# A change to a kernel

A Trainium2 kernel in raw Bass. Each change is traced through the code before it is run; then its result is given, and at the end why.

## The inputs

From the reference program:

~~~python
D_MODEL = 1024
BATCH = 1
SEQ = 2048
DEPTH = 1
CHUNK = 64
N_META = 16
HEAD_DIM = 64
N_Q_HEADS = 16
N_KV_HEADS = 2
Q_PER_KV = N_Q_HEADS // N_KV_HEADS
ATTN_WIDTH = N_Q_HEADS * HEAD_DIM
KV_WIDTH = N_KV_HEADS * HEAD_DIM
WINDOW = 128
WINDOW_CHUNKS = WINDOW // CHUNK
ROT_DIM = HEAD_DIM // 4
ROPE_THETA = 500000.0
POOL_WINDOWS = (2, 4, 8, 16)
N_POOL_GROUPS = len(POOL_WINDOWS)
POOL_WIDTH = D_MODEL
POOL_GROUP_DIM = POOL_WIDTH // N_POOL_GROUPS
MIX_WIDTH = ATTN_WIDTH + POOL_WIDTH
SPLIT_SIZES = (ATTN_WIDTH, KV_WIDTH, KV_WIDTH, ATTN_WIDTH, POOL_WIDTH, POOL_WIDTH)
IN_WIDTH = sum(SPLIT_SIZES)
SPLIT_POINTS = tuple(int(s) for s in np.cumsum(SPLIT_SIZES)[:-1])
EPS = 1e-6
NEG_INF = -1e30
kernel_name = "hymba_swa_sink_pool_hybrid"
_drawn_inputs = setup_inputs
def setup_inputs(seed: int = 0) -> dict:
    key = jax.random.key(seed)
    ks = jax.random.split(key, 9)
    f32 = jnp.float32
    x = jax.random.normal(ks[0], (BATCH, SEQ, D_MODEL), f32)
    meta_tokens = jax.random.normal(ks[1], (N_META, D_MODEL), f32)
    norm_gain = 1.0 + 0.02 * jax.random.normal(ks[2], (DEPTH, D_MODEL), f32)
    w_in = jax.random.normal(ks[3], (DEPTH, D_MODEL, IN_WIDTH), f32) * (D_MODEL ** -0.5)
    attn_sinks = jax.random.normal(ks[4], (DEPTH, N_Q_HEADS), f32)
    w_pool = jax.random.normal(ks[5], (DEPTH, N_POOL_GROUPS, POOL_GROUP_DIM, POOL_GROUP_DIM), f32) * (POOL_GROUP_DIM ** -0.5)
    pool_scale = 1.0 + 0.1 * jax.random.normal(ks[6], (DEPTH, POOL_WIDTH), f32)
    w_out = jax.random.normal(ks[7], (DEPTH, MIX_WIDTH, D_MODEL), f32) * (MIX_WIDTH ** -0.5)
    final_norm_gain = 1.0 + 0.02 * jax.random.normal(ks[8], (D_MODEL,), f32)
    return {"x": x, "meta_tokens": meta_tokens, "norm_gain": norm_gain, "w_in": w_in,
            "attn_sinks": attn_sinks, "w_pool": w_pool, "pool_scale": pool_scale,
            "w_out": w_out, "final_norm_gain": final_norm_gain}
def setup_inputs(seed=0):
    import zlib
    import numpy as np
    out = dict(_drawn_inputs(seed))
    spreads = {}
    factors = {'meta_tokens': 2.77, 'norm_gain': 5.472, 'attn_sinks': 8.0, 'final_norm_gain': 2.996}
    for name, (base, spread) in spreads.items():
        noise = np.random.default_rng([zlib.crc32(name.encode()), seed]).standard_normal(out[name].shape)
        drawn = base * np.exp(spread * noise) if base else spread * noise
        out[name] = jnp.asarray(drawn.astype(out[name].dtype))
    for name, factor in factors.items():
        out[name] = (out[name] * factor).astype(out[name].dtype)
    return out
~~~

## The kernel

This version passes the check below. Parts that the changes do not touch are left out, as marked.

~~~python
from contextlib import ExitStack
import numpy as np
import concourse.bass as bass
from concourse import mybir
F32 = mybir.dt.float32
F32R = mybir.dt.float32r
ACT = mybir.ActivationFunctionType
ALU = mybir.AluOpType
AXX = mybir.AxisListType.X
P = 128
D = 1024
KT = D // P
SEQ = 2048
META = 16
CH = 64
HD = 64
HALVES = 2
TOK = SEQ // HALVES
NTT = TOK // P
NCH = TOK // CH
TB = 512
NTB = TOK // TB
HT = 8
PT = 8
NG = 4
KEYS = META + 2 * CH
KPITCH = KEYS + META
# ... lines 28 to 34 stand in the diff
GROUP_BLOCKS = 6
B_BLOCKS = NG * GROUP_BLOCKS
C_STEPS = HT + PT
TG = 2
# ... lines 39 to 43 left out
def build(nc, x, meta, wa, wb, wp, wo, gain_n, gain_f, consts, ident_d, rot, rot_meta, out):
    ctx = ExitStack()
    with ctx:
# ... lines 47 to 49 left out
        def at(offset, name, shape, dt=F32):
            return nc.alloc_sbuf_tensor_at(name, shape, dt, offset=offset)
        def place(name, shape, dt=F32):
            size = 4 * int(np.prod(shape[1:]))
            offset = cursor[0]
            cursor[0] += (size + 31) // 32 * 32
            return at(offset, name, shape, dt), offset
        zh, zh_at = place("zh", [P, NTT, KT, P], F32R)
        zl, zl_at = place("zl", [P, NTT, KT, P], F32R)
        rows_in = [at(offset + 4 * TPG * D, name, [P, TPG, D]) for name, offset in (("rows0", zh_at), ("rows1", zl_at))]
        gates, g_at = place("gates", [P, HT, TOK])
# ... lines 61 to 63 left out
        qk, qk_at = place("qk", [P, NCH, 1 + HT, CH])
        gates = at(g_at, "gates_all", [P, HT + PT, TOK])
        wraw, _ = place("wraw", [P, 2, 1024])
        wsplit, _ = place("wsplit", [P, 2, 2, 1024], F32R)
        plh, pool_at = place("plh", [P, 2, TOK], F32R)
        pll, _ = place("pll", [P, 2, TOK], F32R)
# ... lines 70 to 74 left out
        r_at = cursor[0]
        pth, pth_at = place("pth", [P, 2, TB], F32R)
        ptl, _ = place("ptl", [P, 2, TB], F32R)
        probs = at(pth_at, "probs", [P, 4, 2 * KEYS])
# ... lines 79 to 88 stand in the diff
        assert cursor[0] <= r_at + 4 * 4096
        xr = at(r_at, "xr", [P, 4, D])
        cursor[0] = r_at + 4 * 4096
        ubuf, u_at = place("ubuf", [P, PRE + TOK])
        rotsrc = at(u_at, "rotsrc", [P, TOK])
        gsh = at(u_at, "gsh", [P, 2, TB], F32R)
        wsum, wsum_at = place("wsum", [P, META + TOK])
# ... lines 96 to 103 stand in the diff
        ident, _ = place("ident", [P, P])
        halo, _ = place("halo", [P, PT, META])
        zm, _ = place("zm", [P, KT, 2, META], F32R)
        cst, _ = place("cst", [P, 32])
        rotm, _ = place("rotm", [P, 2, META])
        stat, _ = place("stat", [P, 72])
        small, _ = place("small", [P, 16])
        assert cursor[0] <= 229344, cursor[0]
        sinks, pscale = cst[:, 10:18], cst[:, 18:26]
        wh, wl = wsplit[:, :, 0, :], wsplit[:, :, 1, :]
        mx, negm, sarg, esink = (stat[:, 8 * i:8 * i + 8] for i in range(4))
        den, dsum, rden, pgate = (stat[:, 8 * i:8 * i + 8] for i in range(4, 8))
# ... lines 116 to 119 left out
        ps = ctx.enter_context(nc.psum_tensor("ps", [P, 8, TB], F32))
        OB, SPARE, PB = 4, 5, (6, 7)
        def sem(name):
            return ctx.enter_context(nc.semaphore(name))
        ident_in = sem("ident_in")
        const_in = sem("const_in")
        meta_in = sem("meta_in")
        gn_first, gn_in = sem("gn_first"), sem("gn_in")
        gf_in = sem("gf_in")
        rot_tab = sem("rot_tab")
        x_first = [sem(f"x_first{i}") for i in range(4)]
        x_in = [sem(f"x_in{i}") for i in range(4)]
        res_in = sem("res_in")
        w_in = [sem(f"w_in{i}") for i in range(2)]
        out_last = sem("out_last")
        out_done = [sem(f"out_done{i}") for i in range(TG)]
        zm_step = sem("zm_step")
        z_ssq, z_std, z_rstd, z_norm, z_t, z_hi, z_lo = (sem("z_" + n) for n in ("ssq", "std", "rstd", "norm", "t", "hi", "lo"))
        w_hi, w_lo, c_used = sem("w_hi"), sem("w_lo"), sem("c_used")
        pb_done = [sem(f"pb_done{i}") for i in range(2)]
        pb_free = [sem(f"pb_free{i}") for i in range(2)]
        rot_in, rot_sw, rot_sin, rot_cos, rot_done = (sem("rot_" + n) for n in ("in", "sw", "sin", "cos", "done"))
        v_in, v_t, v_tok = sem("v_in"), sem("v_t"), sem("v_tok")
        vmm_r, vm_t, vm_hi, vm_done = sem("vmm_r"), sem("vm_t"), sem("vm_hi"), sem("vm_done")
        m_prod, m_sb, m_done, m_ev = sem("m_prod"), sem("m_sb"), sem("m_done"), sem("m_ev")
        km_sw, km_chain, km_done = sem("km_sw"), sem("km_chain"), sem("km_done")
        tanh_r = sem("tanh_r")
        s_done, s_mask, s_max, s_negm, s_sarg, s_exp = (sem("s_" + n) for n in ("done", "mask", "max", "negm", "sarg", "exp"))
# ... lines 148 to 154 stand in the diff
        c_done, h_add = sem("c_done"), sem("h_add")
        f_ssq, f_std, f_rstd, f_out = sem("f_ssq"), sem("f_std"), sem("f_rstd"), sem("f_out")
        zero_r = sem("zero_r")
        eps_r = sem("eps_r")
        psc_r = sem("psc_r")
# ... lines 160 to 164 left out
            return BLOCKS * h + A_TILES + B_BLOCKS + C_STEPS * tg + e
        def use_a(h, a):
            return USES * h + a
        def use_b(h, g, r):
# ... lines 169 to 174 stand in the diff
            return PB[0] if t == 3 else 2 * (t % 3)
        def slot_free(eng, h, pos):
            if isinstance(pos, int) and pos == 2:
                eng.wait_ge(pb_done[0], USES * h + 2)
            elif not isinstance(pos, int) or pos > 2:
                eng.wait_ge(pb_done[1], USES * h + pos - 1)
            elif h > 0:
                slot_free_c(eng, h - 1, TG, pos)
        def slot_free_c(eng, h, tg, e):
            if not isinstance(e, int) or e >= 2:
                eng.wait_ge(c_used, (TG * h + tg) * (C_STEPS - 1) + e - 1)
            elif tg == 0:
                eng.wait_ge(pb_done[1], USES * (h + 1) + e - 1)
            elif e == 0:
# ... lines 189 to 196 left out
        def _(sp):
# ... lines 198 to 224 left out
            for t in range(TPG):
                sp.wait_ge(f_out, NTT * (HALVES - 1) + TPG + t + 1)
                sp.dma_start(out[HALVES - 1, TPG + t], rows[1][:, t, :]).then_inc(out_last, 16)
            sp.wait_ge(out_last, 16 * TPG)
# ... lines 229 to 240 stand in the diff
                gp.dma_start(cos_t[:, :], rot[h, 0]).then_inc(rot_tab, 16)
                gp.dma_start(sin_t[:, :], rot[h, 1]).then_inc(rot_tab, 16)
            def store_rows(h, tg):
                with pool.Fori(0, TPG) as t:
                    pool.wait_ge(f_out, NTT * h + TPG * tg + t + 1)
                    gp.dma_start(out[h, TPG * tg + t], rows[tg][:, t, :]).then_inc(out_done[tg], 16)
            for h in range(HALVES):
                for t in range(4, NTT):
                    pool.wait_ge(z_t, NTT * h + t - 4 + 1)
                    gp.dma_start(xr[:, t - 4, :], x[h, t]).then_inc(x_in[t - 4], 16)
# ... lines 251 to 255 left out
                def times_cos(r):
                    settle(pool)
                    pool.wait_ge(rot_sw, r + 1)
                    gp.tensor_tensor(rotsrc[:, :], rotsrc[:, :], cos_t[:, :], ALU.mult).then_inc(rot_cos, 1)
                times_cos((1 + HT) * h)
                if h == 0:
                    pool.wait_ge(km_sw, 1)
                    gp.tensor_tensor(km[:, :], km[:, :], rotm[:, 0, :], ALU.mult).then_inc(km_chain, 1)
                    gp.tensor_tensor(kms[:, :], kms[:, :], rotm[:, 1, :], ALU.mult).then_inc(km_chain, 1)
                    pool.wait_ge(km_chain, 2)
                    gp.tensor_tensor(km[:, :], km[:, :], kms[:, :], ALU.add).then_inc(km_chain, 1)
# ... lines 267 to 279 stand in the diff
                    last.then_inc(vmm_r, 1)
                if h > 0:
                    store_rows(h - 1, TG - 1)
                with pool.Fori(0, HT) as j:
                    times_cos((1 + HT) * h + 1 + j)
                pool.wait_ge(rot_done, (1 + HT) * (h + 1))
                gp.memset(ubuf[:, 0:PRE - META], 0.0).then_inc(u_halo, 1)
                with pool.Fori(0, NCH // 2) as pair:
# ... lines 288 to 309 stand in the diff
                pool.wait_ge(vw_lo, NCH * (h + 1))
                pool.wait_ge(pb_done[1], USES * (h + 1))
                pool.wait_ge(o_done, NCH * (h + 1) + CREDIT)
                gp.dma_start(gainf[:, :], gain_f).then_inc(gf_in, 16)
                if h + 1 < HALVES:
                    gp.dma_start(gainn[:, :], gain_n).then_inc(gn_in, 16)
                    load_tables(h + 1)
                for tg in range(TG):
                    for t in range(TPG):
                        pool.wait_ge(c_used, (TG * h + tg) * (C_STEPS - 1) + 3 * t + 1)
                        gp.dma_start(rows_in[tg][:, t, :], x[h, TPG * tg + t]).then_inc(res_in, 16)
                        if tg == 0 and h + 1 < HALVES:
                            pool.wait_ge(c_used, (TG * h + tg) * (C_STEPS - 1) + 3 * t + 2)
                            gp.dma_start(xr[:, t, :], x[h + 1, t]).then_inc(x_in[t], 16)
                        if tg == 1:
                            pool.wait_ge(f_out, NTT * h + t + 1)
                            gp.dma_start(out[h, t], rows[0][:, t, :]).then_inc(out_done[0], 16)
                pool.wait_ge(c_used, (TG * h + 1) * (C_STEPS - 1) + HT + 1)
                gp.dma_start(gainf1[:, :], gain_f).then_inc(gf_in, 16)
# ... lines 329 to 331 left out
        def _(act):
            sc = nc.scalar
            def split_hi(h, pos, slot, size=1024):
# ... lines 335 to 341 left out
                sc.activation(wh[:, slot, 0:size], wraw[:, slot, 0:size], ACT.Copy).then_inc(w_hi, 1)
            def square(src, junk, acc):
                return sc.activation(junk, src, ACT.Square, scale=1.0 / 32.0, accum_out=acc)
            def z_head(h, t):
# ... lines 346 to 351 left out
                sc.activation(std[:, t % 4:t % 4 + 1], ssq[:, t % 4:t % 4 + 1], ACT.Sqrt, bias=epst).then_inc(z_std, 1)
            def z_tail(h, t):
                act.wait_ge(z_t, NTT * h + t + 1)
                sc.activation(zh[:, t, :, :].rearrange("p k t -> p (k t)"),
                              ps[:, z_bank(t):z_bank(t) + 2, :].rearrange("p b n -> p (b n)"), ACT.Copy).then_inc(z_hi, 1)
            def final_stats(h, t, spill=junk[:, :]):
# ... lines 358 to 361 left out
                sc.activation(f_sd[:, t % 4:t % 4 + 1], f_ss[:, t % 4:t % 4 + 1], ACT.Sqrt, bias=epst).then_inc(f_std, 1)
            def copy_meta(count):
                act.wait_ge(m_prod, count + 1)
                sc.activation(mprod[0:2 * META, :], ps[0:2 * META, SPARE, 0:2 * P], ACT.Copy).then_inc(m_sb, 1)
            for h in range(HALVES):
# ... lines 367 to 388 left out
                def copy_v(h, tb):
                    act.wait_ge(pb_done[1], use_a(h, 0) + tb + 1)
                    sc.activation(wsum[:, tb * TB:tb * TB + TB], ps[:, PB[1], :], ACT.Copy).then_inc(v_in, 1)
                def copy_k(h, tb):
                    act.wait_ge(pb_done[0], use_a(h, 0) + tb + 1)
                    sc.activation(rotsrc[:, tb * TB:tb * TB + TB], ps[:, (0, PB[0])[tb], :], ACT.Copy).then_inc(rot_in, 1)
# ... lines 395 to 400 left out
                if h == 0:
# ... lines 402 to 404 left out
                    sc.activation(f_sd[0:META, 0:1], f_ss[0:META, 0:1], ACT.Sqrt, bias=epst[0:META]).then_inc(zm_step, 1)
# ... lines 406 to 410 left out
                if h == 0:
                    act.wait_ge(zm_step, 5)
                    sc.activation(zm[:, :, 0, :], ps[:, SPARE, 0:KT * META].rearrange("p (k t) -> p k t", t=META), ACT.Copy).then_inc(zm_step, 1)
# ... lines 414 to 425 left out
                sc.activation(vtok[:, :, :].rearrange("p m f -> p (m f)"), ps[:, 0:2, :].rearrange("p b n -> p (b n)"), ACT.Copy).then_inc(v_tok, 1)
                if h == 0:
                    act.wait_ge(vm_t, 1)
                    sc.activation(vmeta[0:32, :], ps[0:32, SPARE, 0:P], ACT.Copy)
                    sc.activation(vmeta[32:64, :], ps[0:32, SPARE, 0:P], ACT.Copy).then_inc(vm_hi, 1)
                def tanh(use, tb):
                    act.wait_ge(pb_done[tb], use + 1)
                    sc.activation(wsum[:, tb * TB:tb * TB + TB], ps[:, PB[tb], :], ACT.Tanh, scale=0.5).then_inc(tanh_r, 1)
# ... lines 434 to 438 left out
                        tanh(use_a(h, 3 + 2 * j), tb)
                with act.Fori(0, NG) as g:
                    for sub in range(4):
# ... lines 442 to 457 stand in the diff
                            sc.activation(plh[:, sub - 1, :], wsum[:, META:META + TOK], ACT.Copy).then_inc(u_hi, 1)
                        def copy_out(tb):
                            if sub < 2:
# ... lines 461 to 463 left out
                                sc.activation(ubuf[:, PRE + tb * TB:PRE + tb * TB + TB], ps[:, PB[tb], :], ACT.Copy).then_inc(u_in, 1)
# ... lines 465 to 472 left out
                        lo_p, hi_p = slot * CH, slot * CH + CH
                        act.wait_ge(o_done, n + CREDIT)
                        sc.activation(vh[lo_p:hi_p, 0:4:3, :], vtok[lo_p:hi_p, 2 * g + sub // 2, :].rearrange("p (k d) -> p k d", k=2),
                                      ACT.Copy).then_inc(vw_hi, 1)
                        act.wait_ge(t_done, n + 1)
                        for kv in range(2):
                            sc.activation(pth[:, kv, :], ps[:, kv, :], ACT.Copy).then_inc(pt_hi, 1)
                        sc.activation(ptm[0:32, :], ps[0:32, 2, :], ACT.Copy).then_inc(pt_hi, 1)
                        sc.activation(ptm[64:96, :], ps[0:32, 2, :], ACT.Copy).then_inc(pt_hi, 1)
# ... lines 482 to 484 left out
                def gated_hi(tg, e, slot):
                    slot_free_c(act, h, tg, e)
                    sc.activation(gsh[:, slot, :], gates[:, e, tg * TB:tg * TB + TB], ACT.Copy).then_inc(gs_hi, 1)
                act.wait_ge(o_gate, NCH * h + NCH // TG + CREDIT)
                sc.activation(gsh[:, 0, :], gates[:, 0, 0:TB], ACT.Copy).then_inc(gs_hi, 1)
                act.wait_ge(o_gate, NCH * (h + 1) + CREDIT)
                act.wait_ge(pb_free[0], FREES * (h + 1) + CREDIT)
                act.wait_ge(pb_free[1], FREES * (h + 1) + CREDIT)
                for tg in range(TG):
# ... lines 494 to 498 left out
                    for e in range(peeled):
# ... lines 500 to 502 left out
                        elif tg > 0 and h + 1 < HALVES:
# ... lines 504 to 516 left out
        def _(dve):
# ... lines 518 to 556 left out
            for h in range(HALVES):
# ... lines 558 to 561 left out
                def swap(r):
# ... lines 563 to 566 left out
                    ve.tensor_tensor(swapped[:, :], swapped[:, :], sin_t[:, :], ALU.mult).then_inc(rot_sin, 1)
                def rotate(r, dst):
# ... lines 569 to 571 left out
                    ve.tensor_tensor(dst, rotsrc[:, :].rearrange("p (c t) -> p c t", t=CH),
                                     swapped[:, :].rearrange("p (c t) -> p c t", t=CH), ALU.add).then_inc(rot_done, 1)
                def meta_sum(dst, count):
                    dve.wait_ge(m_done, count + 1)
                    ve.tensor_reduce(dst, ps[:, SPARE, 2 * P:2 * P + 2 * META].rearrange("p (l t) -> p t l", l=2), AXX, ALU.add).then_inc(m_ev, 1)
                def silu(dst, use, count, tb):
                    dve.wait_ge(tanh_r, count)
                    ve.scalar_tensor_tensor(dst, wsum[:, tb * TB:tb * TB + TB], 1.0, ps[:, PB[tb], :], ALU.add, ALU.mult).then_inc(pb_free[tb], 1)
# ... lines 580 to 586 left out
                if h == 0:
# ... lines 588 to 590 left out
                    ve.scalar_tensor_tensor(meta_rows[:, :], meta_rows[:, :], f_rs[0:META, 0:1], gainn[0:META, :], ALU.mult, ALU.mult).then_inc(zm_step, 1)
                    dve.wait_ge(const_in, 32)
                    ve.tensor_scalar(pgate, pscale, 0.5, None, ALU.mult).then_inc(psc_r, 1)
                    ve.tensor_scalar(nsinks, sinks, -1.0, None, ALU.mult).then_inc(psc_r, 1)
                    dve.wait_ge(psc_r, 2)
                if h == 0:
                    dve.wait_ge(zm_step, 6)
                    ve.tensor_tensor(zm[:, :, 1, :], ps[:, SPARE, 0:KT * META].rearrange("p (k t) -> p k t", t=META), zm[:, :, 0, :].bitcast(F32), ALU.subtract).then_inc(zm_step, 1)
# ... lines 599 to 601 left out
                if h == 0:
                    meta_sum(km[:, :], 0)
                    dve.wait_ge(m_ev, 1)
                    ve.stream_shuffle(kms[:, :], km[:, :], SWAP).then_inc(km_sw, 1)
                rotate((1 + HT) * h, qk[:, :, 0, :])
# ... lines 607 to 611 left out
                if h == 0:
                    dve.wait_ge(vm_hi, 1)
                    ve.tensor_tensor(vmeta[64:96, :], ps[0:32, SPARE, 0:P], vmeta[0:32, :].bitcast(F32), ALU.subtract).then_inc(vm_done, 1)
                with dve.Fori(0, HT) as j:
# ... lines 616 to 618 left out
                    rotate((1 + HT) * h + 1 + j, qk[:, :, 1 + j, :])
                    if h > 0:
                        dve.wait_ge(out_done[1], 16 * TPG * h)
                    for tb in range(NTB):
                        silu(gates[:, j, tb * TB:tb * TB + TB], use_a(h, 3 + 2 * j), (2 * HT + 2 * PT) * h + 2 * j + tb + 1, tb)
# ... lines 624 to 634 stand in the diff
                        ve.tensor_reduce(mx, scores, AXX, ALU.max).then_inc(s_max, 1)
                        dve.wait_ge(s_max, n + 1)
                        ve.scalar_tensor_tensor(negm, mx, -SCALE, nsinks, ALU.mult, ALU.min).then_inc(s_negm, 1)
                        dve.wait_ge(s_negm, n + 1)
                        ve.tensor_tensor(sarg, negm, sinks, ALU.add).then_inc(s_sarg, 1)
                        if sub in (1, 2):
# ... lines 641 to 645 left out
                            ve.tensor_tensor_scan(wsum[:, :], ubuf[:, META:PRE + TOK], ubuf[:, bass.ds(META - (2 << g), META + TOK)], 0.0,
                                                  ALU.add, ALU.subtract).then_inc(u_sum, 1)
                            dve.wait_ge(u_sum, ut + 1)
                            ve.scalar_tensor_tensor(wsum[:, META:META + TOK], wsum[:, META:META + TOK], cst[:, bass.ds(2 + g, 1)],
                                                    ubuf[:, PRE:PRE + TOK], ALU.mult, ALU.subtract).then_inc(u_pool, 1)
                            if h == 0:
                                ve.tensor_copy(halo[:, 2 * g + sub - 1, :], ubuf[:, TOK + PRE - META:TOK + PRE]).then_inc(u_halo, 1)
# ... lines 653 to 659 stand in the diff
                            ve.tensor_tensor(dsum[:, heads], den[:, heads], esink[:, heads], ALU.add).then_inc(d_sum, 1)
# ... lines 661 to 667 stand in the diff
                        split_lo(block_b(h, g, sub + 1), (sub + 1) % 2, size_b(sub + 1))
                        def gate_tile(tb):
                            if sub >= 2:
                                silu(gates[:, HT + 2 * g + sub - 2, tb * TB:tb * TB + TB], None,
# ... lines 672 to 674 left out
                        lo_p, hi_p = slot * CH, slot * CH + CH
                        dve.wait_ge(vw_hi, n + 1)
                        ve.tensor_tensor(vl[lo_p:hi_p, 0:4:3, :], vtok[lo_p:hi_p, 2 * g + sub // 2, :].rearrange("p (k d) -> p k d", k=2),
                                         vh[lo_p:hi_p, 0:4:3, :].bitcast(F32), ALU.subtract).then_inc(vw_lo, 1)
                        if h == 0 and sub < 2:
                            meta_sum(ubuf[:, PRE - META:PRE], 2 + 2 * g + sub)
                        for kv in range(2):
                            dve.wait_ge(pt_hi, 4 * n + kv + 1)
                            ve.tensor_tensor(ptl[:, kv, :], ps[:, kv, :], pth[:, kv, :].bitcast(F32), ALU.subtract)
                        dve.wait_ge(pt_hi, 4 * n + 4)
                        ve.tensor_tensor(ptm[32:64, :], ps[0:32, 2, :], ptm[0:32, :].bitcast(F32), ALU.subtract).then_inc(pt_lo, 1)
                        gate_tile(1)
                        dve.wait_ge(o_done, n + 1 + CREDIT)
                        gslice = gates[:, 0:HT, bass.ds((4 * g + sub) * CH, CH)]
                        ve.scalar_tensor_tensor(gslice, ps[:, OB, :].rearrange("p (j t) -> p j t", t=CH), 0.5, gslice, ALU.mult, ALU.mult).then_inc(o_gate, 1)
                    split_lo(block_b(h, g, 5), 1, SMALL)
                    for dt in range(2):
                        if dt == 1:
                            split_lo(block_b(h, g, 6), 0)
                        for tb in range(NTB):
                            dve.wait_ge(pb_done[tb], use_b(h, g, 4 + dt) + 1)
                            gt = gates[:, HT + 2 * g + dt, tb * TB:tb * TB + TB]
                            ve.scalar_tensor_tensor(gt, ps[:, PB[tb], :], stat[:, bass.ds(56 + 2 * g + dt, 1)], gt, ALU.mult, ALU.mult).then_inc(pb_free[tb], 1)
                def gated_lo(tg, e, slot):
                    b = C_BLOCKS * h + C_STEPS * tg + e
                    dve.wait_ge(gs_hi, b + 1)
                    ve.tensor_tensor(gsl[:, slot, :], gates[:, e, tg * TB:tg * TB + TB], gsh[:, slot, :].bitcast(F32), ALU.subtract).then_inc(gs_lo, 1)
# ... lines 702 to 735 left out
        def _(pe):
            te = nc.tensor
            def rhs_z(z, tb, k):
                return z[:, tb * (TB // P):(tb + 1) * (TB // P), k, :]
            def project_k0():
                pe.wait_ge(w_hi, block_a(h, 0) + 1)
                for pair in range(2):
                    cols = slice(2 * P * pair, 2 * P * (pair + 1))
                    pe.wait_ge(z_hi, NTT * h + 2 * pair + 2)
                    for k in range(KT):
                        te.matmul(ps[:, 0, cols], wh[:, 0, k * P:k * P + P], zh[:, 2 * pair:2 * pair + 2, k, :], start=pair == 0 and k == 0, stop=False)
                pe.wait_ge(w_lo, block_a(h, 0) + 1)
                for k in range(KT):
                    te.matmul(ps[:, 0, :], wl[:, 0, k * P:k * P + P], rhs_z(zh, 0, k), start=False, stop=False)
                pe.wait_ge(z_lo, NTT * h + 4)
                for k in range(KT):
                    last = te.matmul(ps[:, 0, :], wh[:, 0, k * P:k * P + P], rhs_z(zl, 0, k), start=False, stop=k == KT - 1)
                last.then_inc(pb_done[0], 1)
            def project(slot, tb, k0, k1, bank=None):
                bank = tb if bank is None else bank
                for k in range(k0, k1):
                    w_h, w_l = wh[:, slot, k * P:k * P + P], wl[:, slot, k * P:k * P + P]
                    te.matmul(ps[:, PB[bank], :], w_h, rhs_z(zh, tb, k), start=k == 0, stop=False)
                    te.matmul(ps[:, PB[bank], :], w_h, rhs_z(zl, tb, k), start=False, stop=False)
                    last = te.matmul(ps[:, PB[bank], :], w_l, rhs_z(zh, tb, k), start=False, stop=k == KT - 1)
                if k1 == KT:
                    last.then_inc(pb_done[bank], 1)
                return last
            def project_meta(slot):
                for k in range(KT):
                    last = te.matmul(ps[0:2 * META, SPARE, 0:2 * P], zm[:, k, :, :].rearrange("p l t -> p (l t)"),
                                     wsplit[:, slot, :, k * P:k * P + P], start=k == 0, stop=k == KT - 1)
                last.then_inc(m_prod, 1)
            def turn_meta(count):
                pe.wait_ge(m_sb, count + 1)
                for l in range(2):
                    last = te.matmul(ps[:, SPARE, 2 * P:2 * P + 2 * META], mprod[0:2 * META, l * P:l * P + P],
                                     ident[0:2 * META, 0:2 * META], start=l == 0, stop=l == 1)
                last.then_inc(m_done, 1)
            def z_transpose(h, t):
# ... lines 776 to 778 left out
                elif t > 3:
                    pe.wait_ge(z_lo, NTT * h + t - 2)
                elif h > 0:
                    pe.wait_ge(h_add, NTT * h - TPG + t + 1)
                for k in range(KT):
                    last = te.transpose(ps[:, z_bank(t) + k // 4, (k % 4) * P:(k % 4) * P + P], xr[:, t % 4, k * P:k * P + P], ident[:, :])
                last.then_inc(z_t, 1)
# ... lines 786 to 792 stand in the diff
                    z_transpose(h, t)
                if h > 0:
                    pe.wait_ge(h_add, NTT * h)
                def tile_a(a, slot, bank_free):
# ... lines 797 to 810 left out
                if h == 0:
                    pe.wait_ge(zm_step, 4)
                    for k in range(KT):
                        last = te.transpose(ps[:, SPARE, k * META:k * META + META], meta_rows[:, k * P:k * P + P], ident[0:META, 0:META])
                    last.then_inc(zm_step, 1)
# ... lines 816 to 834 left out
                for m in range(NTT):
                    last = te.transpose(ps[:, m // 4, (m % 4) * P:(m % 4) * P + P], wsum[:, m * P:m * P + P], ident[:, :])
                last.then_inc(v_t, 1)
                if h == 0:
                    pe.wait_ge(vmm_r, 1)
                    te.transpose(ps[0:32, SPARE, 0:P], vmm[:, :], ident[:, :]).then_inc(vm_t, 1)
# ... lines 841 to 844 left out
                with pe.Fori(1, HT) as j:
                    tile_a(2 + 2 * j, 0, lambda tb: pe.wait_ge(pb_free[tb], FREES * h + j + CREDIT))
                    gate_tile(j)
                if h == 0:
                    pe.wait_ge(km_done, 1)
                    pe.wait_ge(vm_done, 1)
                with pe.Fori(0, NG) as g:
                    for sub in range(4):
                        n = NCH * h + 4 * g + sub
# ... lines 854 to 865 stand in the diff
                        def bank_free(tb):
                            if sub in (1, 2):
                                pe.wait_ge(u_in, 2 * (ut - 1) + tb + 1)
                            else:
                                pe.wait_ge(pb_free[tb], FREES * h + HT + 4 * g + sub // 3 + CREDIT)
                        bank_free(0)
                        project(slot, 0, 0, KT)
                        if h == 0 and sub < 2:
                            pe.wait_ge(m_ev, 2 + 2 * g + sub)
# ... lines 875 to 884 stand in the diff
                        last.then_inc(t_done, 1)
                        if h == 0 and sub < 2:
                            turn_meta(2 + 2 * g + sub)
# ... lines 888 to 890 left out
                        pe.wait_ge(o_gate, n + CREDIT)
                        ob = ps[:, OB, :]
                        for kv in range(2):
                            v_h = vh[:, 2 * kv:2 * kv + 2, :].rearrange("p a d -> p (a d)")
                            v_l = vl[:, 2 * kv:2 * kv + 2, :].rearrange("p a d -> p (a d)")
                            te.matmul(ob, v_h, pth[:, kv, :], start=kv == 0, stop=False)
                            te.matmul(ob, v_h, ptl[:, kv, :], start=False, stop=False)
                            te.matmul(ob, v_l, pth[:, kv, :], start=False, stop=False)
                        te.matmul(ob, vmeta[0:96, :], ptm[0:96, :], start=False, stop=True).then_inc(o_done, 1)
                    for dt in range(2):
                        pe.wait_ge(w_lo, block_b(h, g, 4 + dt) + 1)
                        pe.wait_ge(u_lo, PT * h + 2 * g + 2)
                        for tb in range(NTB):
                            pe.wait_ge(pb_free[tb], FREES * h + HT + 4 * g + 2 + dt + CREDIT)
                            mo = ps[:, PB[tb], :]
                            for ct in range(2):
                                m_h, m_l = wh[:, dt, ct * P:ct * P + P], wl[:, dt, ct * P:ct * P + P]
                                te.matmul(mo, m_h, plh[:, ct, tb * TB:tb * TB + TB], start=ct == 0, stop=False)
                                te.matmul(mo, m_h, pll[:, ct, tb * TB:tb * TB + TB], start=False, stop=False)
                                last = te.matmul(mo, m_l, plh[:, ct, tb * TB:tb * TB + TB], start=False, stop=ct == 1)
                            last.then_inc(pb_done[tb], 1)
                for tg in range(TG):
                    def step(e, slot, first=False, final=False, ts=range(TPG)):
# ... lines 914 to 918 left out
                        for t in ts:
                            if first and tg > 0:
                                pe.wait_ge(h_add, NTT * h + (tg - 1) * TPG + t + 1)
                            elif first and t == OB // 2:
                                pe.wait_ge(o_gate, NCH * (h + 1) + CREDIT)
                            elif first and t == PB[0] // 2:
                                for tb in range(NTB):
                                    pe.wait_ge(pb_free[tb], FREES * (h + 1) + CREDIT)
                            g_h, g_l = gsh[:, slot, t * P:t * P + P], gsl[:, slot, t * P:t * P + P]
                            for dh in range(2):
                                w_h, w_l = wh[:, slot, dh * TB:dh * TB + TB], wl[:, slot, dh * TB:dh * TB + TB]
                                co = ps[:, 2 * t + dh, :]
                                te.matmul(co, g_h, w_h, start=first, stop=False)
                                te.matmul(co, g_h, w_l, start=False, stop=False)
                                last = te.matmul(co, g_l, w_h, start=False, stop=final)
                            if final:
                                last.then_inc(c_done, 1)
                        if not final:
                            last.then_inc(c_used, 1)
# ... lines 938 to 949 left out
_INS = ["x", "meta", "wa", "wb", "wp", "wo", "gain_n", "gain_f", "consts", "ident", "rot", "rot_meta"]
def rotary_tables():
    half = HD // 4 // 2
    inv = (np.float32(500000.0) ** (-np.arange(half, dtype=np.float32) * np.float32(2.0 / (HD // 4)))).astype(np.float32)
    ang = np.arange(META + SEQ, dtype=np.float32)[None, :] * inv[:, None]
    cos, sin = np.cos(ang).astype(np.float32), np.sin(ang).astype(np.float32)
    c = np.ones((HD, META + SEQ), np.float32)
    s = np.zeros((HD, META + SEQ), np.float32)
    c[0:half], c[half:2 * half] = cos, cos
    s[0:half], s[half:2 * half] = -sin, sin
    return np.concatenate([c, c]), np.concatenate([s, s])
def kernel(x, meta_tokens, norm_gain, w_in, attn_sinks, w_pool, pool_scale, w_out, final_norm_gain):
# ... lines 962 to 964 left out
    pairs = [np.r_[j * HD:(j + 1) * HD, (HT + j) * HD:(HT + j + 1) * HD] for j in range(HT)]
# ... lines 966 to 983 left out
    consts = np.zeros((P, 32), np.float32)
    consts[:HD, 0] = 1.0
    consts[HD:, 1] = 1.0
    consts[:, 2:6] = [0.5, 0.25, 0.125, 0.0625]
    consts[:, 6] = -1e30
    sinks = np.asarray(attn_sinks)[0]
# ... lines 990 to 996 stand in the diff
    rot_meta = np.stack([cos[:, :META], sin[:, :META]], axis=1)
    arrays = {
        "x": np.asarray(x)[0].reshape(HALVES, NTT, P, D),
# ... lines 1000 to 1003 left out
        "consts": consts, "ident": np.eye(P, dtype=np.float32), "rot": rot, "rot_meta": rot_meta,
# ... lines 1005 to 1007 left out
    for name in _INS:
        a = np.ascontiguousarray(arrays[name])
        ins[f"in_{name}"] = a
        args.append(nc.dram_tensor(f"in_{name}", a.shape, mybir.dt.from_np(a.dtype), kind="ExternalInput").ap())
# ... lines 1012 to 1015 left out
~~~

## The check

Each version is built for the chip and then run in the instruction-level simulator with its race detector on. The run must end, and the outputs must be finite and agree with the reference within bounds. A version can fail by a data race, a semaphore race, a deadlock, NaN or inf, wrong values, a read of memory that it has not written, or a refusal by the build. The simulator fills memory that was never written with NaN and refuses most reads of bytes that still belong to an earlier tile.

## Change 1, to the kernel above

~~~diff
--- before.py
+++ after.py
@@ -28,7 +28,7 @@
 META0 = 2 * CH
 EPS = 1e-6
 SOFTMAX_STEPS = 3
-WARM = 20
+WARM = 36
 SCALE = HD ** -0.5
 PRE = 32
 A_TILES = 2 + 2 * HT
@@ -79,10 +79,8 @@
         ptm, _ = place("ptm", [P, TB], F32R)
         qh, _ = place("qh", [P, HT * CH], F32R)
         ql, _ = place("ql", [P, HT * CH], F32R)
-        kmask, _ = place("kmask", [P, 2, CH])
         km, _ = place("km", [P, META])
         kms, _ = place("kms", [P, META])
-        kmm, _ = place("kmm", [P, 2, META])
         vm, _ = place("vm", [P, META])
         vmm, _ = place("vmm", [P, 2 * META])
         mprod, _ = place("mprod", [P, 2 * P])
@@ -96,8 +94,8 @@
         gsl = at(wsum_at, "gsl", [P, 2, TB], F32R)
         vtok, vtok_at = place("vtok", [P, NTT, P])
         gainf = at(vtok_at, "gainf", [P, D])
-        kh, _ = place("kh", [P, 2, KPITCH], F32R)
-        kl, _ = place("kl", [P, 2, KPITCH], F32R)
+        kh, _ = place("kh", [P, KPITCH], F32R)
+        kl, _ = place("kl", [P, KPITCH], F32R)
         vh, _ = place("vh", [P, 4, HD], F32R)
         vl, _ = place("vl", [P, 4, HD], F32R)
         vmeta, _ = place("vmeta", [P, P], F32R)
@@ -148,7 +146,7 @@
         d_sum, d_rcp, p_ready, t_done = sem("d_sum"), sem("d_rcp"), sem("p_ready"), sem("t_done")
         pt_hi, pt_lo = sem("pt_hi"), sem("pt_lo")
         o_done, o_gate = sem("o_done"), sem("o_gate")
-        qs_hi, qs_lo, ks_m, ks_hi, qs_ready = sem("qs_hi"), sem("qs_lo"), sem("ks_m"), sem("ks_hi"), sem("qs_ready")
+        qs_hi, qs_lo, ks_hi, qs_ready = sem("qs_hi"), sem("qs_lo"), sem("ks_hi"), sem("qs_ready")
         vw_hi, vw_lo = sem("vw_hi"), sem("vw_lo")
         u_in, u_sum, u_pool, u_hi, u_lo, u_halo = (sem("u_" + n) for n in ("in", "sum", "pool", "hi", "lo", "halo"))
         gs_hi, gs_lo, gs_first = sem("gs_hi"), sem("gs_lo"), sem("gs_first")
@@ -169,6 +167,8 @@
             return USES * h + A_TILES + GROUP_BLOCKS * g + r
         LAST_BLOCK = BLOCKS * HALVES - 1
         CREDIT = 1
+        def score_tile(u, kv):
+            return ps[:, 2 * kv + u // 2, u % 2 * KEYS:u % 2 * KEYS + KEYS]
         def settle(eng):
             eng.wait_ge(const_in, 32)
         def z_bank(t):
@@ -229,12 +229,12 @@
         @block.gpsimd
         def _(pool):
             gp = nc.gpsimd
-            gp.memset(kh[:, :, :].bitcast(F32), 0.0).then_inc(zero_r, 1)
+            gp.memset(kh[:, :].bitcast(F32), 0.0).then_inc(zero_r, 1)
             gp.dma_start(ident[:, :], ident_d).then_inc(ident_in, 16)
             gp.dma_start(cst[:, :], consts).then_inc(const_in, 16)
             gp.dma_start(rotm[:, :, :], rot_meta).then_inc(const_in, 16)
             gp.dma_start(meta_rows[:, :], meta).then_inc(meta_in, 16)
-            gp.memset(kl[:, :, :].bitcast(F32), 0.0).then_inc(s_done, CREDIT)
+            gp.memset(kl[:, :].bitcast(F32), 0.0).then_inc(s_done, CREDIT)
             gp.memset(vh[:, :, :].bitcast(F32), 0.0).then_inc(o_gate, CREDIT)
             gp.memset(vl[:, :, :].bitcast(F32), 0.0).then_inc(o_done, CREDIT)
             def load_tables(h):
@@ -267,13 +267,13 @@
                     pool.wait_ge(km_chain, 3)
                     pool.wait_ge(zero_r, 1)
                     pool.wait_ge(s_done, 1)
-                    for kv in range(2):
-                        gp.tensor_tensor(kmm[:, kv, :], km[:, :], cst[:, kv:kv + 1].to_broadcast([P, META]), ALU.mult).then_inc(km_chain, 1)
+                    ends = [slice(0, META), slice(KPITCH - META, KPITCH)]
+                    for end in ends:
+                        gp.tensor_copy(kh[:, end], km[:, :]).then_inc(km_chain, 1)
                     pool.wait_ge(km_chain, 5)
-                    gp.tensor_copy(kh[:, 0, META0:KPITCH].rearrange("p (k t) -> p k t", t=META), kmm[:, :, :]).then_inc(km_chain, 1)
-                    pool.wait_ge(km_chain, 6)
-                    gp.tensor_tensor(kl[:, 0, META0:KPITCH].rearrange("p (k t) -> p k t", t=META), kmm[:, :, :],
-                                     kh[:, 0, META0:KPITCH].bitcast(F32).rearrange("p (k t) -> p k t", t=META), ALU.subtract).then_inc(km_done, 1)
+                    for end in ends:
+                        last = gp.tensor_tensor(kl[:, end], km[:, :], kh[:, end].bitcast(F32), ALU.subtract)
+                    last.then_inc(km_done, 1)
                     pool.wait_ge(m_ev, 2)
                     for kv in range(2):
                         last = gp.tensor_tensor(vmm[:, META * kv:META * kv + META], vm[:, :], cst[:, kv:kv + 1].to_broadcast([P, META]), ALU.mult)
@@ -288,22 +288,18 @@
                     for slot in range(2):
                         n = NCH * h + 2 * pair + slot
                         c = 2 * pair + slot
-                        keys = slice(CH * slot, CH * slot + CH)
+                        keys = slice(META + CH * slot, META + CH * slot + CH)
                         settle(pool)
                         pool.wait_ge(s_done, n + CREDIT)
-                        gp.tensor_tensor(kmask[:, :, :], qk[:, c, 0:1, :].to_broadcast([P, 2, CH]),
-                                         cst[:, 0:2].unsqueeze(2).to_broadcast([P, 2, CH]), ALU.mult).then_inc(ks_m, 1)
+                        gp.tensor_copy(kh[:, keys], qk[:, c, 0, :]).then_inc(ks_hi, 1)
                         gp.tensor_copy(qh[:, :].rearrange("p (j t) -> p j t", t=CH), qk[:, c, 1:1 + HT, :]).then_inc(qs_hi, 1)
-                        settle(pool)
-                        pool.wait_ge(ks_m, n + 1)
-                        gp.tensor_copy(kh[:, :, keys], kmask[:, :, :]).then_inc(ks_hi, 1)
                         settle(pool)
                         pool.wait_ge(qs_hi, n + 1)
                         gp.tensor_tensor(ql[:, :].rearrange("p (j t) -> p j t", t=CH), qk[:, c, 1:1 + HT, :],
                                          qh[:, :].bitcast(F32).rearrange("p (j t) -> p j t", t=CH), ALU.subtract).then_inc(qs_lo, 1)
                         settle(pool)
                         pool.wait_ge(ks_hi, n + 1)
-                        gp.tensor_tensor(kl[:, :, keys], kmask[:, :, :], kh[:, :, keys].bitcast(F32), ALU.subtract).then_inc(qs_ready, 1)
+                        gp.tensor_tensor(kl[:, keys], qk[:, c, 0, :], kh[:, keys].bitcast(F32), ALU.subtract).then_inc(qs_ready, 1)
                 pool.wait_ge(pb_free[1], FREES * (h + 1) - 2 + CREDIT)
                 pool.wait_ge(gs_hi, C_BLOCKS * h + 1)
                 gp.tensor_tensor(gsl[:, 0, :], gates[:, 0, 0:TB], gsh[:, 0, :].bitcast(F32), ALU.subtract).then_inc(gs_first, 1)
@@ -442,16 +438,15 @@
                         n = NCH * h + 4 * g + sub
                         split_hi(h, A_TILES + GROUP_BLOCKS * g + sub + 1, (sub + 1) % 2, size_b(sub + 1))
                         act.wait_ge(s_negm, n + 1)
-                        for u in range(4):
-                            for kv in range(2):
-                                i = sc.activation(probs[:, u, kv * KEYS:kv * KEYS + KEYS], ps[:, u, kv * KEYS:kv * KEYS + KEYS], ACT.Exp,
-                                                  bias=negm[:, 2 * u + kv:2 * u + kv + 1], scale=SCALE,
-                                                  accum_out=den[:, 2 * u + kv:2 * u + kv + 1])
-                            if u == 0:
-                                act.wait_ge(s_sarg, n + 1)
-                                sc.activation(esink, sarg, ACT.Exp)
-                            elif u % 2 == 1:
-                                i.then_inc(s_exp, 1)
+                        for kv in range(2):
+                            for u in range(4):
+                                i = sc.activation(probs[:, u, kv * KEYS:kv * KEYS + KEYS], score_tile(u, kv), ACT.Exp,
+                                                  bias=negm[:, 4 * kv + u:4 * kv + u + 1], scale=SCALE,
+                                                  accum_out=den[:, 4 * kv + u:4 * kv + u + 1])
+                                if kv == 0 and u == 1:
+                                    act.wait_ge(s_sarg, n + 1)
+                                    sc.activation(esink, sarg, ACT.Exp)
+                            i.then_inc(s_exp, 1)
                         if sub in (1, 2):
                             ut = PT * h + 2 * g + sub - 1
                             act.wait_ge(u_pool, ut + 1)
@@ -624,11 +619,11 @@
                 with dve.Fori(0, NG) as g:
                     for sub in range(4):
                         n = NCH * h + 4 * g + sub
-                        scores = ps[:, 0:4, 0:2 * KEYS].rearrange("p u (k s) -> p u k s", k=2)
+                        scores = ps[:, 0:4, 0:2 * KEYS].rearrange("p b (w s) -> p b w s", w=2)
                         dve.wait_ge(s_done, n + 1 + CREDIT)
                         if h == 0 and sub == 0:
                             for kv in range(2):
-                                empty = ps[:, 0:4, kv * KPITCH + CH:kv * KPITCH + 2 * CH]
+                                empty = ps[:, 2 * kv:2 * kv + 2, 0:2 * KEYS].rearrange("p b (w s) -> p b w s", w=2)[:, :, :, CH + META * kv:2 * CH + META * kv]
                                 i = ve.tensor_scalar(empty, empty, cst[:, bass.ds(6 + g, 1)], None, ALU.add)
                                 i.then_inc(s_mask, 1)
                             dve.wait_ge(s_mask, 2 * (g + 1))
@@ -653,7 +648,6 @@
                         if h > 0 and sub < 2:
                             dve.wait_ge(u_halo, 1 + PT + 1 + 2 * g + sub)
                             ve.tensor_copy(ubuf[:, PRE - META:PRE], halo[:, 2 * g + sub, :]).then_inc(u_halo, 1)
-                        pr = probs[:, :, :].rearrange("p u (k s) -> p (u k) s", k=2)
                         for half in range(2):
                             heads = slice(4 * half, 4 * half + 4)
                             dve.wait_ge(s_exp, 2 * n + half + 1)
@@ -661,7 +655,8 @@
                             dve.wait_ge(d_sum, 2 * n + half + 1)
                             ve.reciprocal(rden[:, heads], dsum[:, heads]).then_inc(d_rcp, 1)
                             dve.wait_ge(d_rcp, 2 * n + half + 1)
-                            ve.tensor_tensor(pr[:, heads], pr[:, heads], rden[:, heads].unsqueeze(2).to_broadcast([P, 4, KEYS]), ALU.mult).then_inc(p_ready, 1)
+                            pr = probs[:, :, half * KEYS:half * KEYS + KEYS]
+                            ve.tensor_tensor(pr, pr, rden[:, heads].unsqueeze(2).to_broadcast([P, 4, KEYS]), ALU.mult).then_inc(p_ready, 1)
                         if sub in (1, 2):
                             dve.wait_ge(u_hi, ut + 1)
                             ve.tensor_tensor(pll[:, sub - 1, :], wsum[:, META:META + TOK], plh[:, sub - 1, :].bitcast(F32), ALU.subtract).then_inc(u_lo, 1)
@@ -786,7 +781,7 @@
             pe.wait_ge(zero_r, 1)
             with pe.Fori(0, WARM // 4):
                 for _ in range(4):
-                    te.matmul(ps[:, SPARE, 0:2 * KEYS], kh[:, 0, 0:P], kh[:, :, :].rearrange("p k s -> p (k s)")[:, 0:2 * KEYS], start=True, stop=True)
+                    te.matmul(ps[:, SPARE, 0:KPITCH], kh[:, 0:P], kh[:, :], start=True, stop=True)
             pe.wait_ge(ident_in, 16)
             for h in range(HALVES):
                 for t in range(4):
@@ -854,12 +849,18 @@
                         slot = sub % 2
                         pe.wait_ge(qs_ready, n + 1)
                         for u in range(4):
-                            q_h, q_l = qh[:, u * P:u * P + P], ql[:, u * P:u * P + P]
-                            so = ps[:, u, 0:2 * KEYS]
-                            k_h, k_l = (w[:, :, :].rearrange("p k s -> p (k s)")[:, 0:2 * KEYS] for w in (kh, kl))
-                            te.matmul(so, q_h, k_h, start=True, stop=False)
-                            te.matmul(so, q_h, k_l, start=False, stop=False)
-                            last = te.matmul(so, q_l, k_h, start=False, stop=True)
+                            pair = []
+                            for kv in range(2):
+                                rows_kv = slice(kv * HD, kv * HD + HD)
+                                window = slice(META * (1 - kv), META * (1 - kv) + KEYS)
+                                pair.append((score_tile(u, kv), *(m[rows_kv, u * P:u * P + P] for m in (qh, ql)),
+                                             *(m[rows_kv, window] for m in (kh, kl))))
+                            for so, q_h, q_l, k_h, k_l in pair:
+                                te.matmul(so, q_h, k_h, start=True, stop=False)
+                            for so, q_h, q_l, k_h, k_l in pair:
+                                te.matmul(so, q_h, k_l, start=False, stop=False)
+                            for so, q_h, q_l, k_h, k_l in pair:
+                                last = te.matmul(so, q_l, k_h, start=False, stop=True)
                         last.then_inc(s_done, 1)
                         pe.wait_ge(w_lo, block_b(h, g, sub) + 1)
                         ut = PT * h + 2 * g + sub
@@ -875,10 +876,9 @@
                             project_meta(slot)
                         bank_free(1)
                         project(slot, 1, 0, SOFTMAX_STEPS)
-                        for u in range(4):
-                            if u % 2 == 0:
-                                pe.wait_ge(p_ready, 2 * n + u // 2 + 1)
-                            for kv in range(2):
+                        for kv in range(2):
+                            pe.wait_ge(p_ready, 2 * n + kv + 1)
+                            for u in range(4):
                                 te.transpose(ps[:, kv, u * P:u * P + P], probs[:, u, kv * KPITCH:kv * KPITCH + 2 * CH], ident[:, :])
                         for u in range(4):
                             last = te.transpose(ps[0:32, 2, u * P:u * P + P], probs[:, u, META0:KPITCH], ident[:, :])
@@ -990,7 +990,7 @@
     for u in range(4):
         for kv in range(2):
             for i in range(2):
-                consts[i * CH:(i + 1) * CH, 10 + 2 * u + kv] = sinks[kv * 8 + 2 * u + i]
+                consts[i * CH:(i + 1) * CH, 10 + 4 * kv + u] = sinks[kv * 8 + 2 * u + i]
     consts[:, 18:26] = np.asarray(pool_scale)[0].reshape(PT, P).T
     cos, sin = rotary_tables()
     rot = np.stack([np.stack([t[:, META + h * TOK:META + (h + 1) * TOK] for t in (cos, sin)]) for h in range(HALVES)])
~~~

### Trace

1. Hunks in order.
 - `WARM` 20 to 36.
 - `kmask` and `kmm` are dropped. `kh` and `kl` go from [P,2,160] to [P,160]. `ks_m` is dropped.
 - New `score_tile(u, kv)`: bank 2*kv+u//2, columns (u%2)*144 to +144.
 - Pool memsets reshaped.
 - Meta keys are copied to both ends, 0:16 and 144:160; `km_chain` now ends at 5, then `km_done`.
 - Chunk loop: keys at 16+64*slot, read straight from `qk`; one settle and one wait removed.
 - ACT exp loop goes kv outer, u inner, with `negm` and `den` column 4*kv+u.
 - DVE: `scores` view relabelled, `empty` mask moved, `pr` now one kv half.
 - PE: warm matmul 160 columns wide; scores as 64-row pairs; transposes kv outer.
 - Host: sinks column 10+4*kv+u.

2. Key layout. KEYS=144, KPITCH=160, META0=128. Window for kv0 is 16:160, giving slot 0 at local 0:64, slot 1 at 64:128, meta at 128:144. Window for kv1 is 0:144, giving meta at 0:16, slot 0 at 16:80, slot 1 at 80:144. In `probs`, kv0 fills 0:144 and kv1 fills 144:288, so meta lies at 128:160 and the kv1 keys at 160:288. The transposes read `kv * KPITCH:kv * KPITCH + 2 * CH` (0:128 and 160:288) and `META0:KPITCH` (128:160). Exact match, so the V side needs no change.

3. Is head separation kept without the masks? `qh` rows 0:64 hold head j and rows 64:128 head 8+j, by `pairs`. `rows_kv` takes 0:64 or 64:128 in both q and k, so each contraction stays inside one kv. Operands are lhsT [64,128], rhs [64,144], output 128 partitions. Both start at partition 0 or 64, among the starts the Trainium skill's tensor engine page allows, and lhsT and rhs share the start.

4. Do two row tiles hit one PSUM bank at once? The Trainium skill's PSUM page says two TensorE writes from different row tiles into one bank and quadrant collide. u=0: kv0 bank 0, kv1 bank 2. u=1: again 0 and 2. u=2 and u=3: 1 and 3. Row tile 0 only ever writes banks 0 and 1, row tile 64 only 2 and 3. The nearest neighbours write other banks: `project` into bank 6 after, `ob`, pool mixing or the gate projection in 4, 6, 7 before. No shared bank.

5. Written bits. For u=0 the order is start b0, start b2, add b0, add b2, add b0, add b2. Open groups sit in separate banks. u=1 then starts in b0 at 144:288 and clears b0's bits, but u=0's group there has ended and only bits are cleared, not data. No partial sum is lost. u=2 and u=3 repeat this in banks 1 and 3.

6. `s_done` is attached only to the last kv1 matmul. Does it cover kv0's? Matmuls complete in program order, concurrent row tiles included, as the tensor engine page states. Yes.

7. Reduce order: `scores` is [P,4,2,144], giving index 2*bank+w = 2*(2kv+u//2)+u%2 = 4kv+u. `negm`, `den`, `esink` and the host sinks use 4kv+u. Heads 0:4 are kv0 and 4:8 kv1. `pr = probs[:, :, half * KEYS:...]` is [P,4,144] with `rden[:, heads]` over u. Consistent.

8. Mask: for kv0, banks 0:2, local 64:128; for kv1, banks 2:4, local 80:144. Both are slot 1. At g=0 the constant is -1e30, later 0. Two `s_mask` increments per g, wait 2(g+1): 2, 4, 6, 8. At n=0, `kh` 80:144 holds memset zeros, so the matmul reads written bytes.

9. ACT: kv=0 does u=0, u=1, waits `s_sarg`, writes `esink`, does u=2, u=3, then increments `s_exp`; kv=1 increments again. Values 2n+1 and 2n+2 match the DVE waits. `i` is the u=3 exp, after `esink` in ACT's FIFO. While DVE works on half 0 (`den` 0:4, `probs` 0:144), ACT writes `den` 4:8 and `probs` 144:288: disjoint.

10. Transposes against exp. After `p_ready` 2n+1 PE writes bank 0, while ACT may still read banks 2 and 3. kv0's exps have finished banks 0 and 1, since `p_ready` follows `s_exp`. Bank 1 and bank 2 are written only after 2n+2, when everything is consumed. The meta transpose needs both halves and also comes after 2n+2. No collision.

11. Scores of n+1 now touch bank 2 at once. Its previous readers are the `ptm` copies; DVE waits `pt_hi` 4n+4 before `pt_lo`. PE's own wait on that lies in lines 888 to 890, not printed. The old loop wrote all four banks under the same preceding `qs_ready` wait, so the requirement is identical. `probs` over `pth` is likewise reused only after `s_done`, issued behind PE's output matmuls.

12. Pool meta chain: 2 products, wait 2, sum makes 3, wait 3, two copies make 5, wait 5. Subtractions follow, `km_done` on the second only. Could the first be unfinished? Each Q7 core finishes its share of N before N+1, and completion needs all cores. Covered. Copies overwrite `kh` bytes read by the warm matmuls: `km` derives from `m_done`, issued by PE after warming, through `m_ev` and `km_sw`. Ordered. `kl` memset is covered by `s_done` 1.

13. Chunk loop n=0: wait `s_done` 1; `kh` 16:80 copied, `ks_hi` 1; `qh` copied, `qs_hi` 1; `ql`; wait `ks_hi` 1; `kl`; `qs_ready` 1. n=1 writes 80:144 after `s_done` 2. n=15 waits 16. Every dependent subtraction has its wait, and lanes stay on their own core. The printed users of `ks_m` vanish together.

14. The `kl` subtraction now reads `qk` late. Might `gates_all` overwrite it? If `qk` starts at g_at+32768, chunk c occupies 2304c onward. At n=4g+2 the gate write ends at 8192g+4096, below 2304(4g+3); at n=4g+3 it ends at 8192g+8192, below 9216g+9216. DVE gets there only after `s_done` for n, which follows `qs_ready`, which sits on that very read. Closed. Half 1's rotate also follows those counts.

15. Warm: 36//4 = 9 trips, `kh[:, 0:P]` and 160 columns in bank 5, after `zero_r`. Space only shrinks, by multiples of 32 bytes. PSUM stays untouched by Pool.

16. Weighing: layouts, counts and banks agree throughout. The riskiest new access is the pair of 64-row matmuls running together; `2 * kv + u // 2` keeps the row tiles in separate banks. Remaining doubt is a builder rule on float32r row tiles, on which the Trainium skill does not say, and the unprinted lines. The forecast is a pass.

Verdict before the run: it passes the check (chance of passing: 88 in 100).

### Result

The version passed the check. It also gave the right result on a Trainium2 chip.

## Why change 1 passed

A near version failed with a data race:

~~~text
PsumBankConflict: PSUM bank conflict (core 0): PE WRITE(ps) and the earlier PE WRITE(ps) both use PSUM bank 2, partitions 0-31, and nothing orders them: the earlier instruction is PE instruction #1015 and engine PE is only synchronized with PE instructions through #961. PSUM collision: two Tensor Engine matmuls from different row tiles (stationary operands at SBUF partitions 64 and 0, tiling mode 64x128) write the same PSUM bank quadrant (partitions 0-127 and 0-127) without ordering. The PE array runs different row tiles of one tiling mode concurrently; on trn2 this is NRT error 1004 (PSUM_COLLISION) at 4 or more fp32 columns per matmul and silently wrong sums at 1-2 columns.
[cut]
~~~

From that version to this one (the hunks that bear on the fault; 6 others are left out):

~~~diff
--- before.py
+++ after.py
@@ -168,4 +168,6 @@
         LAST_BLOCK = BLOCKS * HALVES - 1
         CREDIT = 1
+        def score_tile(u, kv):
+            return ps[:, 2 * kv + u // 2, u % 2 * KEYS:u % 2 * KEYS + KEYS]
         def settle(eng):
             eng.wait_ge(const_in, 32)
@@ -848,10 +849,10 @@
                         slot = sub % 2
                         pe.wait_ge(qs_ready, n + 1)
-                        for i in range(4):
+                        for u in range(4):
                             pair = []
-                            for kv, u in ((0, i), (1, (i + 2) % 4)):
+                            for kv in range(2):
                                 rows_kv = slice(kv * HD, kv * HD + HD)
                                 window = slice(META * (1 - kv), META * (1 - kv) + KEYS)
-                                pair.append((ps[:, u, kv * KEYS:kv * KEYS + KEYS], *(m[rows_kv, u * P:u * P + P] for m in (qh, ql)),
+                                pair.append((score_tile(u, kv), *(m[rows_kv, u * P:u * P + P] for m in (qh, ql)),
                                              *(m[rows_kv, window] for m in (kh, kl))))
                             for so, q_h, q_l, k_h, k_l in pair:
~~~

The easiest place to break was the paired 64-row score matmuls. Rows 0:64 (kv 0) and rows 64:128 (kv 1) form different row tiles. The Trainium skill's PSUM page says two such TensorE writes must not meet in one bank and quadrant, and the message reports the same rule.

`score_tile` returns `ps[:, 2 * kv + u // 2, ...]`. kv 0 therefore writes only banks 0 and 1, and kv 1 only banks 2 and 3, for every `u`.

The near version wrote `ps[:, u, ...]` with `for kv, u in ((0, i), (1, (i + 2) % 4))`. Each pair was apart (i=0: banks 0 and 2; i=1: 1 and 3). At i=2, however, kv 0 moved to bank 2, which kv 1 had written at i=0, and nothing orders the two. The message fits: bank 2, stationary operands at partitions 64 and 0, mode 64x128, PE synchronized with itself only through #961 while the earlier write is #1015. It does not name source lines, so that pair is likely the one.

The regrouping also holds elsewhere: `negm`, `den`, the reduce over (bank, w) and the host sinks all use 4*kv+u. Bank 0 is overwritten by transposes only after `p_ready` 2n+1, and bank 1 only after 2n+2.

The trace in hindsight. The forecast was right. Step 4 decided it: it listed the banks per row tile over all four `u`, which is exactly what separates this version from the near one. Steps 7 to 10 closed the index and transpose changes that the new bank map forces.

Step 11 is incomplete where it says "Its previous readers are the ptm copies": the DVE subtraction into `ptm[32:64, :]` also reads `ps[0:32, 2, :]`. The step also rested on unprinted PE waits, and step 14 on an assumed address of `qk`. The recounted numbers of the other steps agree with the code.

The passing build and run settle the doubt in step 16 about float32r row tiles for the builder, and the correct chip result supports it on hardware.

To carry over. When full-array matmuls are split into row tiles, list the PSUM bank of each tile over every loop trip, not only within one pair, and check that no bank passes from one row tile to another without ordering.
